# A change to a kernel

A Trainium2 kernel in Tile for eight cores. Each change is traced through the code before it is run; then its result is given, and at the end why.

## The reference

~~~python
import math
import jax, jax.numpy as jnp
from jax import lax
import numpy as np
D_MODEL = 2048
BATCH = 1
SEQ = 256
DEPTH = 1
MIX_WIDTH = D_MODEL
HEAD_DIM = 128
ATTN_WIDTH = MIX_WIDTH // 2
ATTN_HEADS = ATTN_WIDTH // HEAD_DIM
POOL_WIDTH = MIX_WIDTH - ATTN_WIDTH
POOL_WINDOWS = (2, 4, 8, 16)
POOL_GROUPS = len(POOL_WINDOWS)
POOL_GROUP_WIDTH = POOL_WIDTH // POOL_GROUPS
IN_WIDTH = 3 * ATTN_WIDTH + POOL_WIDTH
MOBA_BLOCK = 256
MOBA_TOPK = 3
Q_CHUNK = 64
REL_BUCKETS = 32
REL_MAX_DIST = 1024
D_FF = 256 * ((8 * D_MODEL // 3 + 255) // 256)
CONV_WIDTH = 3
EPS = 1e-6
NEG = -1e30
kernel_name = 'hybrid_moba_pool_convffn'
def rms_norm(x, g):
    xf = x.astype(jnp.float32)
    y = xf * lax.rsqrt(jnp.mean(xf * xf, axis=-1, keepdims=True) + EPS)
    return (y * g.astype(jnp.float32)).astype(x.dtype)
def rel_bucket(dist):
    n = jnp.maximum(dist, 0)
    max_exact = REL_BUCKETS // 2
    nf = jnp.maximum(n, max_exact).astype(jnp.float32)
    large = max_exact + (jnp.log(nf / max_exact) / math.log(REL_MAX_DIST / max_exact)
                         * (REL_BUCKETS - max_exact)).astype(jnp.int32)
    large = jnp.minimum(large, REL_BUCKETS - 1)
    return jnp.where(n < max_exact, n, large)
def moba_attention(q, k, v, rel_bias):
    B, H, S, Dh = q.shape
    nb = -(-S // MOBA_BLOCK)
    S_pad = nb * MOBA_BLOCK
    pad = ((0, 0), (0, 0), (0, S_pad - S), (0, 0))
    q, k, v = jnp.pad(q, pad), jnp.pad(k, pad), jnp.pad(v, pad)
    K = min(MOBA_TOPK, nb)
    kb = k.reshape(B, H, nb, MOBA_BLOCK, Dh)
    vb = v.reshape(B, H, nb, MOBA_BLOCK, Dh)
    k_mean = jnp.mean(kb.astype(jnp.float32), axis=3)
    gate = jnp.einsum('bhsd,bhnd->bhsn', q.astype(jnp.float32), k_mean)
    q_blk = jnp.arange(S_pad) // MOBA_BLOCK
    past = jnp.arange(nb)[None, :] < q_blk[:, None]
    gate = jnp.where(past, gate, NEG)
    _, sel = lax.top_k(gate, K)
    n_chunks = S_pad // Q_CHUNK
    sel_chunks = sel.reshape(B, H, n_chunks, Q_CHUNK, K).transpose(2, 0, 1, 3, 4)
    b_idx = jnp.arange(B)[:, None, None, None]
    h_idx = jnp.arange(H)[None, :, None, None]
    offs = jnp.arange(MOBA_BLOCK)
    scale = Dh ** -0.5
    def chunk(args):
        c, sel_c = args
        q0 = c * Q_CHUNK
        own = q0 // MOBA_BLOCK
        qc = lax.dynamic_slice_in_dim(q, q0, Q_CHUNK, axis=2)
        q_pos = q0 + jnp.arange(Q_CHUNK)
        k_sel = kb[b_idx, h_idx, sel_c]
        v_sel = vb[b_idx, h_idx, sel_c]
        s_sel = jnp.einsum('bhqd,bhqnkd->bhqnk', qc, k_sel).astype(jnp.float32) * scale
        kpos_sel = sel_c[..., None] * MOBA_BLOCK + offs
        bias_sel = rel_bias[h_idx[..., None], rel_bucket(q_pos[:, None, None] - kpos_sel)]
        valid = (sel_c < own)[..., None]
        s_sel = jnp.where(valid, s_sel + bias_sel.astype(jnp.float32), NEG)
        s_sel = s_sel.reshape(B, H, Q_CHUNK, K * MOBA_BLOCK)
        k_own = lax.dynamic_index_in_dim(kb, own, axis=2, keepdims=False)
        v_own = lax.dynamic_index_in_dim(vb, own, axis=2, keepdims=False)
        s_own = jnp.einsum('bhqd,bhkd->bhqk', qc, k_own).astype(jnp.float32) * scale
        dist_own = q_pos[:, None] - (own * MOBA_BLOCK + offs)[None, :]
        bias_own = rel_bias[:, rel_bucket(dist_own)].astype(jnp.float32)
        s_own = jnp.where(dist_own >= 0, s_own + bias_own, NEG)
        probs = jax.nn.softmax(jnp.concatenate([s_sel, s_own], axis=-1), axis=-1)
        p_sel = probs[..., :K * MOBA_BLOCK].reshape(
            B, H, Q_CHUNK, K, MOBA_BLOCK).astype(v.dtype)
        p_own = probs[..., K * MOBA_BLOCK:].astype(v.dtype)
        return (jnp.einsum('bhqnk,bhqnkd->bhqd', p_sel, v_sel)
                + jnp.einsum('bhqk,bhkd->bhqd', p_own, v_own))
    outs = lax.map(chunk, (jnp.arange(n_chunks), sel_chunks))
    out = outs.transpose(1, 0, 3, 2, 4).reshape(B, S_pad, H * Dh)
    return out[:, :S]
def multiscale_pool(p, pool_w, pool_scale):
    B, S, C = p.shape
    pf = p.astype(jnp.float32)
    csum = jnp.concatenate([jnp.zeros((B, 1, C), jnp.float32), jnp.cumsum(pf, axis=1)], axis=1)
    t = jnp.arange(S)
    outs = []
    for g, w in enumerate(POOL_WINDOWS):
        sl = slice(g * POOL_GROUP_WIDTH, (g + 1) * POOL_GROUP_WIDTH)
        cg = csum[:, :, sl]
        start = jnp.maximum(t + 1 - w, 0)
        count = jnp.minimum(t + 1, w).astype(jnp.float32)[None, :, None]
        mixed = (cg[:, 1:] - cg[:, start]) / count - pf[:, :, sl]
        outs.append(jnp.einsum('bsc,cd->bsd', mixed.astype(p.dtype), pool_w[g]))
    return jnp.concatenate(outs, axis=-1) * pool_scale
def conv_ffn(h, w_up, conv_w, conv_b, w_down):
    u = h @ w_up
    S = u.shape[1]
    u_pad = jnp.pad(u, ((0, 0), (CONV_WIDTH - 1, 0), (0, 0)))
    y = conv_b
    for i in range(CONV_WIDTH):
        y = y + conv_w[i] * u_pad[:, i:i + S]
    gate, val = jnp.split(y, 2, axis=-1)
    return (jax.nn.silu(gate) * val) @ w_down
def setup_float32(seed: int = 0) -> dict:
    key = jax.random.key(0)
    ks = jax.random.split(key, 16)
    f32 = jnp.float32
    nrm = lambda k, shape, s: jax.random.normal(k, shape, f32) * s
    return {
        'x': nrm(ks[0], (BATCH, SEQ, D_MODEL), 1.0),
        'attn_norm_g': 1.0 + nrm(ks[1], (DEPTH, D_MODEL), 0.02),
        'w_in': nrm(ks[2], (DEPTH, D_MODEL, IN_WIDTH), D_MODEL ** -0.5),
        'q_norm_g': 1.0 + nrm(ks[3], (DEPTH, HEAD_DIM), 0.02),
        'k_norm_g': 1.0 + nrm(ks[4], (DEPTH, HEAD_DIM), 0.02),
        'rel_bias': nrm(ks[5], (ATTN_HEADS, REL_BUCKETS), 0.5),
        'pool_w': nrm(ks[6], (DEPTH, POOL_GROUPS, POOL_GROUP_WIDTH, POOL_GROUP_WIDTH), POOL_GROUP_WIDTH ** -0.5),
        'pool_scale': 1.0 + nrm(ks[7], (DEPTH, POOL_WIDTH), 0.1),
        'w_out': nrm(ks[8], (DEPTH, MIX_WIDTH, D_MODEL), MIX_WIDTH ** -0.5),
        'ffn_norm_g': 1.0 + nrm(ks[9], (DEPTH, D_MODEL), 0.02),
        'w_up': nrm(ks[10], (DEPTH, D_MODEL, 2 * D_FF), D_MODEL ** -0.5),
        'conv_w': nrm(ks[11], (DEPTH, CONV_WIDTH, 2 * D_FF), CONV_WIDTH ** -0.5),
        'conv_b': nrm(ks[12], (DEPTH, 2 * D_FF), 0.01),
        'w_down': nrm(ks[13], (DEPTH, D_FF, D_MODEL), D_FF ** -0.5),
    }
def reference_float32(x, attn_norm_g, w_in, q_norm_g, k_norm_g, rel_bias, pool_w, pool_scale,
              w_out, ffn_norm_g, w_up, conv_w, conv_b, w_down):
    B, S, _ = x.shape
    def heads(t):
        return t.reshape(B, S, ATTN_HEADS, HEAD_DIM).transpose(0, 2, 1, 3)
    for l in range(DEPTH):
        h = rms_norm(x, attn_norm_g[l])
        proj = h @ w_in[l]
        q, k, v, p = jnp.split(proj, [ATTN_WIDTH, 2 * ATTN_WIDTH, 3 * ATTN_WIDTH], axis=-1)
        q = rms_norm(heads(q), q_norm_g[l])
        k = rms_norm(heads(k), k_norm_g[l])
        a = moba_attention(q, k, heads(v), rel_bias)
        m = multiscale_pool(p, pool_w[l], pool_scale[l])
        x = x + jnp.concatenate([a, m], axis=-1) @ w_out[l]
        x = x + conv_ffn(rms_norm(x, ffn_norm_g[l]), w_up[l], conv_w[l], conv_b[l], w_down[l])
    return x
_drawn_inputs = setup_float32
def setup_float32(seed=0):
    import zlib
    import numpy as np
    out = dict(_drawn_inputs(seed))
    spreads = {}
    factors = {'attn_norm_g': 4.403, 'q_norm_g': 8.0, 'k_norm_g': 8.0, 'ffn_norm_g': 4.177, 'conv_b': 8.0}
    for name, (base, spread) in spreads.items():
        noise = np.random.default_rng([zlib.crc32(name.encode()), seed]).standard_normal(out[name].shape)
        drawn = base * np.exp(spread * noise) if base else spread * noise
        out[name] = __import__('jax').numpy.asarray(drawn.astype(out[name].dtype))
    for name, factor in factors.items():
        out[name] = (out[name] * factor).astype(out[name].dtype)
    return out
def setup_inputs():
    return {k: jnp.asarray(v).astype(jnp.bfloat16) for k, v in setup_float32(0).items()}
def reference(**inputs):
    out = reference_float32(**{k: v.astype(jnp.float32) for k, v in inputs.items()})
    return jax.tree.map(lambda v: v.astype(jnp.bfloat16), out)
~~~

## The kernel

This version passes the check below. Lines that stand in the diff are not repeated here, as marked.

~~~python
import numpy as np
import ml_dtypes
from concourse import mybir, bass
from concourse.masks import make_identity
ACT = mybir.ActivationFunctionType
ALU = mybir.AluOpType
AX = mybir.AxisListType
BF = mybir.dt.bfloat16
F32 = mybir.dt.float32
F16 = mybir.dt.float16
EPS = 1e-6
D = 2048
FF = 5632
FC = 704
NEG = -1e30
BUCKET_STARTS = list(range(17)) + [21, 27, 35, 46, 59, 77, 99, 128, 166, 216]
def input_shard_spec():
    return {}
def bucket_table():
    tab = np.zeros((33, 384), np.float32)
    for m in range(384):
        dist = 255 - m
        if dist < 0:
            tab[32, m] = 1.0
        else:
            tab[sum(1 for s in BUCKET_STARTS if s <= dist) - 1, m] = 1.0
    return tab.astype(ml_dtypes.bfloat16)
def pool_table():
    tab = np.zeros((4, 256, 256), np.float32)
    for g, w in enumerate((2, 4, 8, 16)):
        for t in range(256):
            lo = max(t + 1 - w, 0)
            tab[g, lo:t + 1, t] = 1.0 / (t + 1 - lo)
            tab[g, t, t] -= 1.0
    return tab.reshape(4 * 256, 256).astype(ml_dtypes.bfloat16)
def kernel(tc, ins, outs):
    nc = tc.nc
    out = outs[0]
    x, w_in, w_out, w_up, w_down = ins["x"], ins["w_in"], ins["w_out"], ins["w_up"], ins["w_down"]
    onehot_d = nc.inline_tensor(bucket_table(), name="bucket_onehot")
    pool_d = nc.inline_tensor(pool_table(), name="pool_mix")
    pid = nc.sync.partition_id()
    grp = pid // 2
    from contextlib import ExitStack
    with ExitStack() as es:
        sb = es.enter_context(tc.sbuf_pool(name="sbuf", bufs=1))
        wk = es.enter_context(tc.sbuf_pool(name="work", bufs=2))
        pp = es.enter_context(tc.psum_pool(name="ps", bufs=1))
        dp = es.enter_context(tc.tile_pool(name="dram", bufs=1, space=bass.MemoryType.DRAM))
        es.enter_context(tc.manual_schedule(engines={
            mybir.EngineType.PE, mybir.EngineType.Activation, mybir.EngineType.DVE,
            mybir.EngineType.Pool, mybir.EngineType.SP}))
        g_pool = sb.tile([128, 8, 256], BF, name="g_pool")
        g_attn = sb.tile([128, 8, 256], BF, name="g_attn")
        g_h = [sb.tile([128, 8, 256], BF, name=f"g_h{m}") for m in range(2)]
        g_ss = sb.tile([128, 256], BF, name="g_ss")
        g_act = [sb.tile([128, 8, 256], BF, name=f"g_act{i}") for i in range(5)]
        g_acth = sb.tile([64, 8, 256], BF, name="g_acth")
        g_out = [sb.tile([128, 8, 256], BF, name=f"g_out{t}") for t in range(2)]
        shared = [g_pool, g_attn, *g_h, g_ss, *g_act, g_acth, *g_out]
        cc = es.enter_context(tc.collective(
            replica_groups=[list(range(8))], shared_outs=[t[:] for t in shared], sems=len(shared)))
        sems = iter(cc.sems)
        def gather(dst, src, pattern="R p f -> S p R f"):
            s = next(sems)
            inc = cc.remote_dma_broadcast_einops(dst[:], src[:], remote_sem=s, repeat=pattern)
            cc.wait_inc(s, inc, acquire=[dst[:]])
        def after(dma, ins):
# ... lines 69 to 79 stand in the diff
        V.tensor_copy(idh[:], ident[:])
        relc = sb.tile([33, 1], BF, name="relc")
        V.memset(relc[:], NEG)
# ... lines 83 to 115 stand in the diff
        wov = w_out[0].rearrange("(k p) c -> p k c", p=128)
        for k in (8, 12, 0, 4):
            sp.dma_start(out=wO[:, k:k + 4, :], in_=wov[:, k:k + 4, bass.ds(pid * 256, 256)])
        wU = sb.tile([128, 2, 8, 2 * FC], BF, name="wU")
        wuv = w_up[0].rearrange("(R m p) c -> p m R c", m=2, p=128)
        wUh = sb.tile([128, 2, 8, 128], BF, name="wUh")
        def load_up(c0, cn, m):
            return [sp.dma_start(out=wU[:, m, r:r + 4, h_ * FC + c0:h_ * FC + c0 + cn],
                                 in_=wuv[:, m, r:r + 4, bass.ds(base + pid * FC + c0, cn)])
                    for h_, base in enumerate((0, FF)) for r in range(0, 8, 4)]
        upA0 = load_up(384, 320, 0)
        upA1 = load_up(384, 320, 1)
        upB0 = load_up(0, 384, 0)
        upB1 = load_up(0, 384, 1)
        wD = sb.tile([128, 5, 8, 256], BF, name="wD")
        wDh = sb.tile([64, 8, 256], BF, name="wDh")
        wdv = w_down[0].rearrange("(R q) c -> q R c", q=FC)
        for i in (3, 4, 5, 0, 1, 2):
            if i == 5:
                sp.dma_start(out=wDh[:], in_=wdv[640:704, :, bass.ds(pid * 256, 256)])
# ... lines 136 to 214 stand in the diff
        xevac(1, 3, "A")
        xevac(1, 2, "V")
        V.tensor_copy(rbf[:], rinv[:])
        V.tensor_tensor(fix[:], rbf[:], rms[:], op=ALU.mult)
# ... lines 219 to 266 stand in the diff
        rqk = sb.tile([128, 2, 2], F32, name="rqk")
# ... lines 268 to 300 stand in the diff
        pPT = [pp.tile([128, 1 + t, 128], BF, name=f"pPT{t}", tag=f"b{t}") for t in range(2)]
# ... lines 302 to 337 stand in the diff
        for t in range(2):
            for j in range(t + 1):
                T.matmul(paT[t][:], vs[:, j, :], PT[t][:, j, :], start=j == 0, stop=j == t)
        A.copy(aT[:, 0:128], paT[0][:])
# ... lines 342 to 349 stand in the diff
                T.transpose(pcr[:, c:c + 4], crow[:, h_, j * 128:(j + 1) * 128], ident[0:4, 0:4])
            T.transpose(pcr[h_ * 64:h_ * 64 + 64, 48:52], crow[:, h_, 640:704], ident[0:4, 0:4])
        V.tensor_copy(col[:, 8:52], pcr[:, 8:52])
        px = [pp.tile([128, 256], F32, name=f"px{m}", tag=f"b{6 + m}") for m in range(2)]
        hs = [sb.tile([128, 256], BF, name=f"hs{m}") for m in range(2)]
        x1b = [sb.tile([128, 256], BF, name=f"x1b{m}") for m in range(2)]
        sq = [sb.tile([128, 256], BF, name=f"sq{m}") for m in range(2)]
        for m in range(2):
            for t in range(2):
                T.matmul(px[m][:, t * 128:(t + 1) * 128], xmy[:, t, m * 128:(m + 1) * 128], ident[:], start=t == 0, stop=False)
# ... lines 360 to 366 stand in the diff
            gather(g_h[m], hs[m])
            A.activation(sq[m][:], px[m][:], ACT.Square)
        pss = pp.tile([16, 256], F32, name="pss", tag="b6")
        for m in range(2):
            A.copy(x1b[m][:], px[m][:])
        for m in range(2):
            T.matmul(pss[:], blk[:], sq[m][:], start=m == 0, stop=m == 1)
        ssp = sb.tile([16, 256], BF, name="ssp")
        V.tensor_copy(ssp[:], pss[:])
        gather(g_ss, ssp, "R p f -> S (R p) f")
        after(upA1[0], hs_done)
        def half_cols(m):
            for h_ in range(2):
                V.tensor_copy(wUh[:, m, :, h_ * 64:h_ * 64 + 64], wU[:, m, :, h_ * FC + 640:h_ * FC + 704])
        pu = [pp.tile([128, 2, 256], F32, name=f"pu{i}", tag=f"b{i}") for i in range(6)]
        def up(i, m, hs_=(0, 1)):
            for h_ in hs_ if i < 5 else (0,):
                for r in range(8):
                    wt = wU[:, m, r, h_ * FC + i * 128:h_ * FC + (i + 1) * 128] if i < 5 else wUh[:, m, r, :]
                    T.matmul(pu[i][:, h_, :], wt, g_h[m][:, r, :], start=m == 0 and r == 0 and h_ == 0,
                             stop=m == 1 and r == 7 and (h_ == 1 or i == 5))
        r2 = sb.tile([128, 256], F32, name="r2")
        act = [sb.tile([128, 256], BF, name=f"act{i}") for i in range(5)] + [sb.tile([64, 256], BF, name="acth")]
        def finish(q, i):
            nh = 2 if i < 5 else 1
            u = ub[q % 2]
            V.tensor_tensor(u[:, 0:nh, 2:258], pu[i][:, 0:nh, :], r2[:].unsqueeze(1).to_broadcast([128, nh, 256]), op=ALU.mult)
            y = wk.tile([128, 2, 256], BF, name="y", tag="y")
            z = wk.tile([128, 2, 256], BF, name="z", tag="z")
            for h_ in range(nh):
                A.activation(y[:, h_, :], u[:, h_, 2:258], ACT.Identity, bias=cbc(h_, i), scale=cwc(h_, i, 2))
                A.activation(z[:, h_, :], u[:, h_, 1:257], ACT.Identity, scale=cwc(h_, i, 1))
                V.scalar_tensor_tensor(y[:, h_, :], u[:, h_, 0:256], cwc(h_, i, 0), y[:, h_, :], op0=ALU.mult, op1=ALU.add)
                V.tensor_tensor(y[:, h_, :], y[:, h_, :], z[:, h_, :], op=ALU.add)
            sg = wk.tile([128, 256], BF, name="sg", tag="sg")
            if i < 5:
                A.activation(sg[:], y[:, 0, :], ACT.Silu)
                V.tensor_tensor(act[i][:], sg[:], y[:, 1, :], op=ALU.mult)
                gather(g_act[i], act[i])
            else:
                yv = wk.tile([64, 256], BF, name="yv", tag="yv")
                A.copy(yv[:], y[64:128, 0, :])
                A.activation(sg[0:64, :], y[0:64, 0, :], ACT.Silu)
                V.tensor_tensor(act[5][:], sg[0:64, :], yv[:], op=ALU.mult)
                gather(g_acth, act[5])
        half_cols(0)
        up(3, 0, (0,))
        up(4, 0, (0,))
        up(3, 0, (1,))
        up(4, 0, (1,))
        up(5, 0)
        pssb = pp.tile([128, 256], F32, name="pssb", tag="b7")
        T.matmul(pssb[:], ones[:], g_ss[:], start=True, stop=True)
        A.activation(r2[:], pssb[:], ACT.Sqrt, bias=eps[:], scale=1.0 / D)
        V.reciprocal(r2[:], r2[:])
        A.activation(warm[:], eps[:], ACT.Silu)
        half_cols(1)
        up(3, 1)
        finish(0, 3)
        up(4, 1)
        finish(1, 4)
        up(5, 1)
        finish(2, 5)
        up(0, 0)
        up(1, 0)
        up(0, 1)
        finish(3, 0)
        up(2, 0)
        up(1, 1)
        finish(4, 1)
        up(2, 1)
        finish(5, 2)
        po = [pp.tile([128, 256], F32, name=f"po{t}", tag=f"b{6 + t}") for t in range(2)]
        ob = [sb.tile([128, 256], BF, name=f"ob{t}") for t in range(2)]
        def down(t, tiles):
            ts_ = slice(t * 128, (t + 1) * 128)
            for i in tiles:
                for r in range(8):
                    lhs, rhs = (g_act[i][:, r, ts_], wD[:, i, r, :]) if i < 5 else (g_acth[:, r, ts_], wDh[:, r, :])
                    T.matmul(po[t][:], lhs, rhs, start=False, stop=i == 2 and r == 7)
# ... lines 447 to 458 stand in the diff
~~~

## The check

Each version is built for the chip and then run in the instruction-level simulator with its race detector on. The run must end, and the outputs must be finite and agree with the reference within bounds. A version can fail by a data race, a semaphore race, a deadlock, NaN or inf, wrong values, a read of memory that it has not written, or a refusal by the build. The simulator fills memory that was never written with NaN and refuses most reads of bytes that still belong to an earlier tile. Tile gives a tile its slot at its first write; tiles of one tag take their slots in the order in which the code first writes them, while other ready work may be reordered; a deadlock over slots is found when the kernel is built.

## Change 1, to the kernel above

~~~diff
--- before.py
+++ after.py
@@ -69,11 +69,17 @@
             tc.add_manual_dep(dma.ins, ins.ins.name, mybir.DependencyInfo(
                 mybir.DependencyClass.Sync, mybir.DependencyReason.DATA), reason="load order")
         V, A, T, sp, gp = nc.vector, nc.scalar, nc.tensor, nc.sync, nc.gpsimd
+        zero = sb.tile([128, 512], BF, name="zero")
+        V.memset(zero[:], 0.0)
+        pwarm = pp.tile([128, 512], F32, name="pwarm", tag="b0")
+        for n in range(10):
+            T.matmul(pwarm[:], zero[:, 0:128], zero[:], start=True, stop=True)
         grow = sb.tile([16, 128], BF, name="grow")
         gp.dma_start(out=grow[:], in_=ins["attn_norm_g"][0].rearrange("(k p) -> k p", p=128))
-        onehot = sb.tile([33, 384], BF, name="onehot")
         ident = sb.tile([128, 128], BF, name="ident")
         make_identity(nc, ident[:])
+        onehot = sb.tile([33, 384], BF, name="onehot")
+        gp.dma_start(out=onehot[:], in_=onehot_d[:, :])
         gpid = gp.partition_id()
         ggrp = gpid // 2
         idh = sb.tile([128, 128], F16, name="idh")
@@ -83,33 +89,110 @@
         eps = sb.tile([128, 1], F32, name="eps")
         V.memset(eps[:], EPS)
         warm = sb.tile([128, 1], F32, name="warm")
-        gp.dma_start(out=onehot[:], in_=onehot_d[:, :])
         A.activation(warm[:], eps[:], ACT.Sqrt)
         ones = sb.tile([128, 128], BF, name="ones")
         V.memset(ones[:], 1.0)
+        rows = sb.tile([5, 128], BF, name="rows")
+        gp.dma_start(out=rows[0:1, :], in_=ins["q_norm_g"][:, :])
+        gp.dma_start(out=rows[1:2, :], in_=ins["k_norm_g"][:, :])
+        rv = sb.tile([128, 3], BF, name="rv")
+        pb = pp.tile([128, 3], F32, name="pb", tag="b7")
+        psg = pp.tile([128, 16], BF, name="psg", tag="b2")
+        T.transpose(psg[:], grow[:], ident[0:16, 0:16])
+        for c in range(3):
+            T.matmul(pb[:, c:c + 1], onehot[:, c * 128:(c + 1) * 128], relc[:], start=c == 0, stop=c == 2)
         xs = [sb.tile([128, D], BF, name=f"x{t}") for t in range(2)]
         for t in range(2):
             for c in range(0, D, 1024):
                 sp.dma_start(out=xs[t][:, c:c + 1024], in_=x[0, t * 128:(t + 1) * 128, c:c + 1024])
+        sp.dma_start(out=relc[0:32, :], in_=ins["rel_bias"][bass.ds(pid, 1), :].rearrange("a (p f) -> (a p) f", f=1))
+        xT = sb.tile([128, 16, 256], F16, name="xT")
+        ssx = sb.tile([128, 2, 3], F32, name="ssx")
+        rms = sb.tile([128, 2], F32, name="rms")
+        rinv = sb.tile([128, 2], F32, name="rinv")
+        rbf = sb.tile([128, 2], BF, name="rbf")
+        fix = sb.tile([128, 2], F32, name="fix")
+        rx = sb.tile([128, 2], F32, name="rx")
+        epsx = sb.tile([128, 2], F32, name="epsx")
+        diag = [sb.tile([128, 128], BF, name=f"diag{t}") for t in range(2)]
+        junk = sb.tile([128, 1024], BF, name="junk")
+        junk2 = sb.tile([128, 512], BF, name="junk2")
+        gT = sb.tile([128, 16], F32, name="gT")
+        col = sb.tile([128, 52], F32, name="col")
+        def squares(t):
+            A.activation(junk[:], xs[t][:, 0:1024], ACT.Square, accum_out=ssx[:, t, 0:1])
+            V.scalar_tensor_tensor(junk2[:], xs[t][:, 1024:1536], 1.0, xs[t][:, 1024:1536],
+                                   op0=ALU.mult, op1=ALU.mult, accum_out=ssx[:, t, 1:2])
+            A.activation(junk[:, 0:512], xs[t][:, 1536:D], ACT.Square, accum_out=ssx[:, t, 2:3])
+        def make_diag(t):
+            V.tensor_reduce(rms[:, t:t + 1], ssx[:, t, :], axis=AX.X, op=ALU.add)
+            A.activation(rms[:, t:t + 1], rms[:, t:t + 1], ACT.Sqrt, bias=eps[:], scale=1.0 / D)
+            V.reciprocal(rinv[:, t:t + 1], rms[:, t:t + 1])
+            V.tensor_scalar(diag[t][:], ident[:], rinv[:, t:t + 1], None, op0=ALU.mult)
+        pts = {}
+        def xpose(t, js):
+            for j in js:
+                pt = pts[t, j] = pp.tile([128, 4, 128], F32, name="pt", tag=f"b{3 + (4 * t + j) % 4}")
+                for k in range(4):
+                    T.matmul(pt[:, k, :], xs[t][:, (4 * j + k) * 128:(4 * j + k + 1) * 128], diag[t][:],
+                             start=k == 0, stop=k == 3)
+        def xevac(t, j, eng):
+            pt, k0 = pts[t, j], 4 * j
+            if eng == "V":
+                V.tensor_tensor(xT[:, k0:k0 + 4, t * 128:(t + 1) * 128], pt[:],
+                                gT[:, k0:k0 + 4].unsqueeze(2).to_broadcast([128, 4, 128]), op=ALU.mult)
+            else:
+                for k in range(4):
+                    A.activation(xT[:, k0 + k, t * 128:(t + 1) * 128], pt[:, k, :], ACT.Identity,
+                                 scale=gT[:, k0 + k:k0 + k + 1])
+        pqk = [pp.tile([128, 256], F32, name=f"pqk{t}", tag=f"b{t}") for t in range(2)]
+        def proj(t, ks):
+            for k in ks:
+                T.matmul(pqk[t][:], xT[:, k, t * 128:(t + 1) * 128], wA[:, k, 0:256], start=k == 0, stop=k == 15)
+        squares(0)
+        make_diag(0)
+        V.tensor_copy(gT[:], psg[:])
+        rv_done = V.tensor_copy(rv[:], pb[:])
+        strip = dp.tile([1, 384], BF, name="strip")
+        strip_done = gp.dma_start(out=strip[0].rearrange("(c p) -> p c", p=128), in_=rv[:])
+        gp.dma_start(out=rows[2:3, :], in_=ins["pool_scale"][:, bass.ds(gpid * 128, 128)])
+        gp.dma_start(out=rows[3:5, :], in_=ins["ffn_norm_g"][0:1, bass.ds(gpid * 256, 256)].rearrange("a (j c) -> (a j) c", c=128))
+        flip = sb.tile([128, 128], BF, name="flip")
+        gp.memset(flip[:], 0.0)
+        gp.affine_select(out=flip[:], in_=flip[:], compare_op=ALU.not_equal, fill=1.0, base=-127,
+                         pattern=[[1, 128]], channel_multiplier=1)
+        bias = sb.tile([128, 256], BF, name="bias")
+        strip_r = strip[:, :].rearrange("a f -> (a f)")
+        gp.dma_start(out=bias[:], in_=bass.AP(strip_r.tensor, strip_r.offset, [[1, 128], [1, 256]]))
+        pm = sb.tile([128, 2, 256], BF, name="pm")
+        gp.dma_start(out=pm[:], in_=pool_d[bass.ds(ggrp * 256, 256), :].rearrange("(k p) t -> p k t", p=128))
+        pw = sb.tile([128, 2, 128], BF, name="pw")
+        gp.dma_start(out=pw[:], in_=ins["pool_w"][0].rearrange("g (k p) d -> p (g k) d", p=128)[:, bass.ds(ggrp * 2, 2), bass.ds(gpid % 2 * 128, 128)])
+        crow = sb.tile([4, 2, FC], BF, name="crow")
+        gp.dma_start(out=crow[0:3, :, :], in_=ins["conv_w"][0].rearrange("i (h f) -> i h f", h=2)[:, :, bass.ds(gpid * FC, FC)])
+        gp.dma_start(out=crow[3:4, :, :], in_=ins["conv_b"].rearrange("i (h f) -> i h f", h=2)[:, :, bass.ds(gpid * FC, FC)])
+        blk = sb.tile([128, 16], BF, name="blk")
+        gp.memset(blk[:], 1.0)
+        gp.affine_select(out=blk[:], in_=blk[:], compare_op=ALU.is_ge, fill=0.0, base=0,
+                         pattern=[[-8, 16]], channel_multiplier=1)
+        gp.affine_select(out=blk[:], in_=blk[:], compare_op=ALU.is_ge, fill=0.0, base=7,
+                         pattern=[[8, 16]], channel_multiplier=-1)
+        ub = [sb.tile([128, 2, 258], BF, name=f"ub{i}") for i in range(2)]
+        for i in range(2):
+            gp.memset(ub[i][:, :, 0:2], 0.0)
         wA = sb.tile([128, 16, 640], BF, name="wA")
         wiv = w_in[0].rearrange("(k p) c -> p k c", p=128)
-        def load_in(s, k, n):
-            ks = slice(k, k + n)
-            return sp.dma_start(out=wA[:, ks, s * 128:(s + 1) * 128], in_=wiv[:, ks, bass.ds(s * 1024 + pid * 128, 128)])
-        def load_p(k):
-            ks = slice(k, k + 4)
-            sp.dma_start(out=wA[:, ks, 384:640], in_=wiv[:, ks, bass.ds(3072 + grp * 256, 256)])
-        sp.dma_start(out=relc[0:32, :], in_=ins["rel_bias"][bass.ds(pid, 1), :].rearrange("a (p f) -> (a p) f", f=1))
         held = {}
-        load_p(0)
-        load_p(4)
         for k, n in ((0, 4), (4, 4), (8, 4), (12, 2), (14, 2)):
             for s in range(2):
-                held[s, k] = load_in(s, k, n)
-        load_p(8)
-        load_p(12)
+                held[s, k] = sp.dma_start(out=wA[:, k:k + n, s * 128:(s + 1) * 128],
+                                          in_=wiv[:, k:k + n, bass.ds(s * 1024 + pid * 128, 128)])
         for k in range(0, 16, 4):
-            load_in(2, k, 4)
+            held[3, k] = sp.dma_start(out=wA[:, k:k + 4, 384:640], in_=wiv[:, k:k + 4, bass.ds(3072 + grp * 256, 256)])
+        for k in range(0, 16, 4):
+            sp.dma_start(out=wA[:, k:k + 4, 256:384], in_=wiv[:, k:k + 4, bass.ds(2048 + pid * 128, 128)])
+        after(held[0, 8], rv_done)
+        after(held[3, 4], strip_done)
         xmy = sb.tile([128, 2, 256], BF, name="xmy")
         sp.dma_start(out=xmy[:], in_=x[0].rearrange("(t p) c -> p t c", p=128)[:, :, bass.ds(pid * 256, 256)])
         wO = sb.tile([128, 16, 256], BF, name="wO")
@@ -136,79 +219,14 @@
                 continue
             for r in range(0, 8, 4):
                 sp.dma_start(out=wD[:, i, r:r + 4, :], in_=wdv[i * 128:(i + 1) * 128, r:r + 4, bass.ds(pid * 256, 256)])
-        pm = sb.tile([128, 2, 256], BF, name="pm")
-        rows = sb.tile([5, 128], BF, name="rows")
-        gp.dma_start(out=rows[0:1, :], in_=ins["q_norm_g"][:, :])
-        gp.dma_start(out=rows[1:2, :], in_=ins["k_norm_g"][:, :])
-        gp.dma_start(out=rows[2:3, :], in_=ins["pool_scale"][:, bass.ds(gpid * 128, 128)])
-        gp.dma_start(out=rows[3:5, :], in_=ins["ffn_norm_g"][0:1, bass.ds(gpid * 256, 256)].rearrange("a (j c) -> (a j) c", c=128))
-        pb = pp.tile([1, 384], F32, name="pb", tag="b7")
-        rv = sb.tile([1, 384], BF, name="rv")
-        flip = sb.tile([128, 128], BF, name="flip")
-        gp.memset(flip[:], 0.0)
-        gp.affine_select(out=flip[:], in_=flip[:], compare_op=ALU.not_equal, fill=1.0, base=-127,
-                         pattern=[[1, 128]], channel_multiplier=1)
-        blk = sb.tile([128, 16], BF, name="blk")
-        gp.memset(blk[:], 1.0)
-        gp.affine_select(out=blk[:], in_=blk[:], compare_op=ALU.is_ge, fill=0.0, base=0,
-                         pattern=[[-8, 16]], channel_multiplier=1)
-        gp.affine_select(out=blk[:], in_=blk[:], compare_op=ALU.is_ge, fill=0.0, base=7,
-                         pattern=[[8, 16]], channel_multiplier=-1)
-        ub = [sb.tile([128, 2, 258], BF, name=f"ub{i}") for i in range(2)]
-        for i in range(2):
-            gp.memset(ub[i][:, :, 0:2], 0.0)
-        xT = sb.tile([128, 16, 256], F16, name="xT")
-        ssx = sb.tile([128, 2, 3], F32, name="ssx")
-        rms = sb.tile([128, 2], F32, name="rms")
-        rinv = sb.tile([128, 2], F32, name="rinv")
-        rbf = sb.tile([128, 2], BF, name="rbf")
-        fix = sb.tile([128, 2], F32, name="fix")
-        rx = sb.tile([128, 2], F32, name="rx")
-        epsx = sb.tile([128, 2], F32, name="epsx")
-        diag = [sb.tile([128, 128], BF, name=f"diag{t}") for t in range(2)]
-        junk = sb.tile([128, 1024], BF, name="junk")
-        junk2 = sb.tile([128, 512], BF, name="junk2")
-        psg = pp.tile([128, 16], BF, name="psg", tag="b2")
-        T.transpose(psg[:], grow[:], ident[0:16, 0:16])
-        gT = sb.tile([128, 16], F32, name="gT")
-        V.tensor_copy(gT[:], psg[:])
-        def squares(t):
-            A.activation(junk[:], xs[t][:, 0:1024], ACT.Square, accum_out=ssx[:, t, 0:1])
-            V.scalar_tensor_tensor(junk2[:], xs[t][:, 1024:1536], 1.0, xs[t][:, 1024:1536],
-                                   op0=ALU.mult, op1=ALU.mult, accum_out=ssx[:, t, 1:2])
-            A.activation(junk[:, 0:512], xs[t][:, 1536:D], ACT.Square, accum_out=ssx[:, t, 2:3])
-        def make_diag(t):
-            V.tensor_reduce(rms[:, t:t + 1], ssx[:, t, :], axis=AX.X, op=ALU.add)
-            A.activation(rms[:, t:t + 1], rms[:, t:t + 1], ACT.Sqrt, bias=eps[:], scale=1.0 / D)
-            V.reciprocal(rinv[:, t:t + 1], rms[:, t:t + 1])
-            V.tensor_scalar(diag[t][:], ident[:], rinv[:, t:t + 1], None, op0=ALU.mult)
-        pts = {}
-        def xpose(t, js):
-            for j in js:
-                pt = pts[t, j] = pp.tile([128, 4, 128], F32, name="pt", tag=f"b{3 + (4 * t + j) % 4}")
-                for k in range(4):
-                    T.matmul(pt[:, k, :], xs[t][:, (4 * j + k) * 128:(4 * j + k + 1) * 128], diag[t][:],
-                             start=k == 0, stop=k == 3)
-        def xevac(t, j, eng):
-            pt, k0 = pts[t, j], 4 * j
-            if eng == "V":
-                V.tensor_tensor(xT[:, k0:k0 + 4, t * 128:(t + 1) * 128], pt[:],
-                                gT[:, k0:k0 + 4].unsqueeze(2).to_broadcast([128, 4, 128]), op=ALU.mult)
-            else:
-                for k in range(4):
-                    A.activation(xT[:, k0 + k, t * 128:(t + 1) * 128], pt[:, k, :], ACT.Identity,
-                                 scale=gT[:, k0 + k:k0 + k + 1])
-        squares(0)
-        make_diag(0)
         xpose(0, range(4))
-        T.matmul(pb[:], relc[:], onehot[:], start=True, stop=True)
         squares(1)
         xevac(0, 0, "V")
         make_diag(1)
-        rv_done = A.copy(rv[:], pb[:])
         xevac(0, 1, "A")
         xevac(0, 2, "V")
         xevac(0, 3, "A")
+        proj(0, range(0, 4))
         xpose(1, range(4))
         xevac(1, 0, "V")
         xevac(1, 1, "V")
@@ -219,48 +237,24 @@
         V.reciprocal(rx[:], fix[:])
         V.tensor_tensor(fix[:], fix[:], fix[:], op=ALU.mult)
         V.tensor_scalar(epsx[:], fix[:], EPS, None, op0=ALU.mult)
-        pqk = [pp.tile([128, 256], F32, name=f"pqk{t}", tag=f"b{t}") for t in range(2)]
-        def proj(ks):
+        proj(0, range(4, 12))
+        proj(1, range(0, 12))
+        prow = pp.tile([128, 8], BF, name="prow", tag="b3")
+        T.transpose(prow[:, 0:5], rows[:], ident[0:5, 0:5])
+        V.tensor_copy(col[:, 0:5], prow[:, 0:5])
+        V.tensor_scalar(col[:, 0:1], col[:, 0:1], 128.0 ** -0.5, None, op0=ALU.mult)
+        for k in (12, 14):
             for t in range(2):
-                for k in ks:
-                    T.matmul(pqk[t][:], xT[:, k, t * 128:(t + 1) * 128], wA[:, k, 0:256], start=k == 0, stop=k == 15)
-        ppp = [pp.tile([128, 256], F32, name=f"ppp{t}", tag=("b2", "b7")[t]) for t in range(2)]
-        def pool_proj(t, ks):
-            for k in ks:
-                T.matmul(ppp[t][:], xT[:, k, t * 128:(t + 1) * 128], wA[:, k, 384:640], start=k == 0, stop=k == 15)
-        strip = dp.tile([1, 384], BF, name="strip")
-        strip_done = gp.dma_start(out=strip[:, :], in_=rv[:])
-        after(held[0, 4], rv_done)
-        after(held[0, 12], strip_done)
-        crow = sb.tile([4, 2, FC], BF, name="crow")
-        gp.dma_start(out=crow[0:3, :, :], in_=ins["conv_w"][0].rearrange("i (h f) -> i h f", h=2)[:, :, bass.ds(gpid * FC, FC)])
-        gp.dma_start(out=crow[3:4, :, :], in_=ins["conv_b"].rearrange("i (h f) -> i h f", h=2)[:, :, bass.ds(gpid * FC, FC)])
-        bias = sb.tile([128, 256], BF, name="bias")
-        strip_r = strip[:, :].rearrange("a f -> (a f)")
-        hank = bass.AP(strip_r.tensor, strip_r.offset, [[1, 128], [1, 256]])
-        gp.dma_start(out=bias[:], in_=hank)
-        gp.dma_start(out=pm[:], in_=pool_d[bass.ds(ggrp * 256, 256), :].rearrange("(k p) t -> p k t", p=128))
-        pw = sb.tile([128, 2, 128], BF, name="pw")
-        gp.dma_start(out=pw[:], in_=ins["pool_w"][0].rearrange("g (k p) d -> p (g k) d", p=128)[:, bass.ds(ggrp * 2, 2), bass.ds(gpid % 2 * 128, 128)])
-        for k in (0, 4):
-            for t in range(2):
-                pool_proj(t, range(k, k + 4))
-        for k, n in ((0, 4), (4, 4), (8, 4), (12, 2), (14, 2)):
-            proj(range(k, k + n))
-        col = sb.tile([128, 52], F32, name="col")
+                proj(t, range(k, k + 2))
         def cwc(h_, j, i):
             c = 8 + 4 * (h_ * 5 + j) + i if j < 5 else 48 + i
             return col[:, c:c + 1]
         def cbc(h_, j):
             return cwc(h_, j, 3)
-        def pool_half(k):
-            for t in range(2):
-                pool_proj(t, range(k, k + 4))
-        pool_half(8)
-        prow = pp.tile([128, 8], BF, name="prow", tag="b6")
-        T.transpose(prow[:, 0:5], rows[:], ident[0:5, 0:5])
-        V.tensor_copy(col[:, 0:5], prow[:, 0:5])
-        V.tensor_scalar(col[:, 0:1], col[:, 0:1], 128.0 ** -0.5, None, op0=ALU.mult)
+        ppp = [pp.tile([128, 256], F32, name=f"ppp{t}", tag=("b2", "b7")[t]) for t in range(2)]
+        def pool_proj(t, ks):
+            for k in ks:
+                T.matmul(ppp[t][:], xT[:, k, t * 128:(t + 1) * 128], wA[:, k, 384:640], start=k == 0, stop=k == 15)
         qk = sb.tile([128, 2, 2, 128], F16, name="qk")
         vs = sb.tile([128, 2, 128], BF, name="vs")
         ssq = sb.tile([128, 2, 2], F32, name="ssq")
@@ -268,33 +262,6 @@
         qkT = sb.tile([128, 2, 256], F16, name="qkT")
         pqt = [pp.tile([128, 2, 128], F16, name=f"pqt{t}", tag=("b3", "b6")[t]) for t in range(2)]
         pS = [pp.tile([128, 128 * (t + 1)], F32, name=f"pS{t}", tag=f"b{4 + t}") for t in range(2)]
-        for t in range(2):
-            w = 128 * (t + 1)
-            T.matmul(pS[t][:], flip[:], bias[:, 256 - w:256], start=True, stop=False)
-        for t in range(2):
-            for j in range(2):
-                A.activation(junk[:, 0:128], pqk[t][:, j * 128:(j + 1) * 128], ACT.Square, accum_out=ssq[:, t, j:j + 1])
-            A.activation(rqk[:, t, :], ssq[:, t, :], ACT.Sqrt, bias=epsx[:, t:t + 1], scale=1.0 / 128)
-            V.reciprocal(rqk[:, t, :], rqk[:, t, :])
-            V.tensor_tensor(qk[:, t, :, :], pqk[t][:].rearrange("p (j d) -> p j d", j=2),
-                            rqk[:, t, :].unsqueeze(2).to_broadcast([128, 2, 128]), op=ALU.mult)
-            for j in range(2):
-                T.transpose(pqt[t][:, j, :], qk[:, t, j, :], idh[:])
-            if t == 0:
-                pool_half(12)
-        A.activation(warm[:], eps[:], ACT.Exp)
-        for t in range(2):
-            V.tensor_tensor(qkT[:, :, t * 128:(t + 1) * 128], pqt[t][:],
-                            col[:, 0:2].unsqueeze(2).to_broadcast([128, 2, 128]), op=ALU.mult)
-        ps_ = [sb.tile([128, 256], BF, name=f"p{t}") for t in range(2)]
-        for t in range(2):
-            A.activation(ps_[t][:], ppp[t][:], ACT.Identity, scale=rx[:, t:t + 1])
-        pv = pp.tile([128, 2, 128], F32, name="pv", tag="b7")
-        def v_proj(ks):
-            for t in range(2):
-                for k in ks:
-                    T.matmul(pv[:, t, :], xT[:, k, t * 128:(t + 1) * 128], wA[:, k, 256:384],
-                             start=k == 0 and t == 0, stop=k == 15 and t == 1)
         P = [sb.tile([128, 128 * (t + 1)], BF, name=f"P{t}") for t in range(2)]
         mx = sb.tile([128, 2], F32, name="mx")
         sm = sb.tile([128, 2], F32, name="sm")
@@ -302,36 +269,74 @@
         PT = [sb.tile([128, 1 + t, 128], BF, name=f"PT{t}") for t in range(2)]
         paT = [pp.tile([128, 128], F32, name=f"paT{t}", tag=f"b{3 + t}") for t in range(2)]
         aT = sb.tile([128, 256], BF, name="aT")
-        for t in range(2):
+        ps_ = [sb.tile([128, 256], BF, name=f"p{t}") for t in range(2)]
+        pv = pp.tile([128, 2, 128], F32, name="pv", tag="b6")
+        pmx = [pp.tile([128, 256], F32, name=f"pmx{c}", tag=("b2", "b7")[c]) for c in range(2)]
+        mxT = sb.tile([128, 2, 256], BF, name="mxT")
+        pmt = pp.tile([128, 256], F32, name="pmt", tag="b5")
+        mT = sb.tile([128, 256], BF, name="mT")
+        def v_proj(ks):
+            for t in range(2):
+                for k in ks:
+                    T.matmul(pv[:, t, :], xT[:, k, t * 128:(t + 1) * 128], wA[:, k, 256:384],
+                             start=k == 0 and t == 0, stop=k == 15 and t == 1)
+        def bias_add(t):
+            w = 128 * (t + 1)
+            T.matmul(pS[t][:], flip[:], bias[:, 256 - w:256], start=True, stop=False)
+        def qk_xpose(t):
+            for j in range(2):
+                T.transpose(pqt[t][:, j, :], qk[:, t, j, :], idh[:])
+            V.tensor_tensor(qkT[:, :, t * 128:(t + 1) * 128], pqt[t][:],
+                            col[:, 0:2].unsqueeze(2).to_broadcast([128, 2, 128]), op=ALU.mult)
+        def score(t):
             w = 128 * (t + 1)
             T.matmul(pS[t][:], qkT[:, 0, t * 128:(t + 1) * 128], qkT[:, 1, 0:w], start=False, stop=True)
             V.tensor_reduce(mx[:, t:t + 1], pS[t][:], axis=AX.X, op=ALU.max, negate=True)
             A.activation(P[t][:], pS[t][:], ACT.Exp, bias=mx[:, t:t + 1], accum_out=sm[:, t:t + 1])
-        pmx = [pp.tile([128, 256], F32, name=f"pmx{c}", tag=("b2", "b6")[c]) for c in range(2)]
-        mxT = sb.tile([128, 2, 256], BF, name="mxT")
-        pmt = pp.tile([128, 256], F32, name="pmt", tag="b2")
-        mT = sb.tile([128, 256], BF, name="mT")
-        for c in range(2):
-            T.matmul(pmx[c][:], ps_[0][:, c * 128:(c + 1) * 128], pm[:, 0, :], start=True, stop=False)
-            T.matmul(pmx[c][:, 128:256], ps_[1][:, c * 128:(c + 1) * 128], pm[:, 1, 128:256], start=False, stop=True)
-        for t in range(2):
+        def p_xpose(t):
             V.reciprocal(sm[:, t:t + 1], sm[:, t:t + 1])
             V.tensor_scalar(P[t][:], P[t][:], sm[:, t:t + 1], None, op0=ALU.mult)
             for j in range(t + 1):
                 T.transpose(pPT[t][:, j, :], P[t][:, j * 128:(j + 1) * 128], ident[:])
-            if t == 0:
-                A.copy(PT[t][:], pPT[t][:])
-                v_proj(range(0, 4))
-                A.copy(mxT[:, 0, :], pmx[0][:])
-                V.tensor_copy(mxT[:, 1, :], pmx[1][:])
-            else:
-                A.copy(PT[t][:], pPT[t][:])
-                v_proj(range(4, 8))
+            A.copy(PT[t][:], pPT[t][:])
+        for t in range(2):
+            for j in range(2):
+                A.activation(junk[:, 0:128], pqk[t][:, j * 128:(j + 1) * 128], ACT.Square, accum_out=ssq[:, t, j:j + 1])
+            A.activation(rqk[:, t, :], ssq[:, t, :], ACT.Sqrt, bias=epsx[:, t:t + 1], scale=1.0 / 128)
+            V.reciprocal(rqk[:, t, :], rqk[:, t, :])
+            V.tensor_tensor(qk[:, t, :, :], pqk[t][:].rearrange("p (j d) -> p j d", j=2),
+                            rqk[:, t, :].unsqueeze(2).to_broadcast([128, 2, 128]), op=ALU.mult)
+        A.activation(warm[:], eps[:], ACT.Exp)
+        pool_proj(0, range(0, 4))
+        pool_proj(1, range(0, 4))
+        qk_xpose(0)
+        pool_proj(0, range(4, 8))
+        qk_xpose(1)
+        bias_add(0)
+        bias_add(1)
+        pool_proj(1, range(4, 8))
+        score(0)
+        pool_proj(0, range(8, 12))
+        score(1)
+        pool_proj(1, range(8, 12))
+        p_xpose(0)
+        pool_proj(0, range(12, 16))
+        p_xpose(1)
+        pool_proj(1, range(12, 16))
+        A.activation(ps_[0][:], ppp[0][:], ACT.Identity, scale=rx[:, 0:1])
+        V.tensor_scalar(ps_[1][:], ppp[1][:], rx[:, 1:2], None, op0=ALU.mult)
+        v_proj(range(0, 4))
+        v_proj(range(4, 8))
+        for c in range(2):
+            T.matmul(pmx[c][:], ps_[0][:, c * 128:(c + 1) * 128], pm[:, 0, :], start=True, stop=False)
+            T.matmul(pmx[c][:, 128:256], ps_[1][:, c * 128:(c + 1) * 128], pm[:, 1, 128:256], start=False, stop=True)
+        A.copy(mxT[:, 0, :], pmx[0][:])
+        V.tensor_copy(mxT[:, 1, :], pmx[1][:])
+        v_proj(range(8, 12))
         for c in range(2):
             T.matmul(pmt[:], pw[:, c, :], mxT[:, c, :], start=c == 0, stop=c == 1)
-        V.tensor_scalar(mT[:], pmt[:], col[:, 2:3], None, op0=ALU.mult)
+        mT_done = V.tensor_scalar(mT[:], pmt[:], col[:, 2:3], None, op0=ALU.mult)
         gather(g_pool, mT)
-        v_proj(range(8, 12))
         v_proj(range(12, 16))
         A.activation(vs[:, 0, :], pv[:, 0, :], ACT.Identity, scale=rx[:, 0:1])
         V.tensor_scalar(vs[:, 1, :], pv[:, 1, :], rx[:, 1:2], None, op0=ALU.mult)
@@ -342,8 +347,8 @@
         aT_done = V.tensor_copy(aT[:, 128:256], paT[1][:])
         gather(g_attn, aT)
         A.activation(warm[:], eps[:], ACT.Sqrt)
-        after(upA0[1], aT_done)
-        pcr = pp.tile([128, 64], BF, name="pcr", tag="b5")
+        after(upA0[2], aT_done)
+        pcr = pp.tile([128, 64], BF, name="pcr", tag="b0")
         for h_ in range(2):
             for j in range(5):
                 c = 8 + 4 * (h_ * 5 + j)
@@ -360,7 +365,6 @@
         for m in range(2):
             for r in range(8):
                 T.matmul(px[m][:], wO[:, 8 + r, m * 128:(m + 1) * 128], g_pool[:, r, :], start=False, stop=False)
-        for m in range(2):
             for r in range(8):
                 T.matmul(px[m][:], wO[:, r, m * 128:(m + 1) * 128], g_attn[:, r, :], start=False, stop=r == 7)
             hs_done = V.tensor_scalar(hs[m][:], px[m][:], col[:, 3 + m:4 + m], None, op0=ALU.mult)
@@ -447,12 +451,16 @@
         for t in range(2):
             for m in range(2):
                 T.matmul(po[t][:, m * 128:(m + 1) * 128], x1b[m][:, t * 128:(t + 1) * 128], ident[:], start=m == 0, stop=False)
-        down(0, (3, 4, 5, 0, 1))
-        down(1, (3, 4, 5))
-        down(0, (2,))
+        down(0, (3, 4))
+        down(1, (3, 4))
+        down(0, (5,))
+        down(1, (5,))
+        down(0, (0, 1, 2))
         down(1, (0, 1, 2))
         for t in range(2):
-            ts_ = slice(t * 128, (t + 1) * 128)
-            V.tensor_copy(ob[t][:], po[t][:])
+            ob_done = V.tensor_copy(ob[t][:], po[t][:])
             gather(g_out[t], ob[t])
-            sp.dma_start(out=out[0, ts_, :], in_=g_out[t][:].rearrange("p r c -> p (r c)"))
+        for t in range(2):
+            st = sp.dma_start(out=out[0, t * 128:(t + 1) * 128, :], in_=g_out[t][:].rearrange("p r c -> p (r c)"))
+            if t == 0:
+                after(st, ob_done)
~~~

### Trace

1. Hunks in order.
 - 69: adds `zero`, `pwarm` (tag b0, 128×512 fp32) and ten matmuls. The `onehot` DMA moves up.
 - 83: adds `rows` loads. `pb` becomes [128,3] on b7, `psg` stays on b2, and three `pb` matmuls appear. The `relc[0:32]` DMA moves. `squares`, `make_diag`, `xpose`, `xevac` and `proj` are redefined earlier. `rv` becomes [128,3] and `strip` is written through a rearranged view. Pool-queue loads are regrouped, and `wA` loads are reordered with two `after` edges.
 - 136–219: the moved blocks go, and `proj(0, 0..3)` is inserted before `xpose(1, ...)`.
 - 219–302: projections, `prow` (now b3), pool projections, scores, `pv` (now b6), `pmx[1]` (now b7) and `pmt` (now b5) are reordered.
 - 342: `upA0[2]` is held, `pcr` moves to b0.
 - 360: the two `m` loops merge.
 - 447: the order of `down` and of the output stores changes.

2. Warm-up: `pwarm` is 512×4 = 2048 bytes, one bank. Its operands are bf16 SBUF zeros written by `V.memset(zero[:], 0.0)`. Nothing reads `pwarm`. The next b0 tile is `pqk[0]`, written by the same tensor queue, where matmuls complete in program order. `zero` takes 1 KiB per partition, a small growth.

3. `pb`: operands are `onehot[:, c*128:(c+1)*128]` (33×128) and `relc[:]` (33×1), so column c holds the bias of m = 128c+p. Trips: c=0 has start and clears the bank's bits; c=1 and c=2 write other columns whose bits are clear, so they overwrite. The Trainium skill's PSUM page gives that rule for disjoint columns in a bank. Shape and accumulation hold. `rv` is 128×3, and `strip[0].rearrange("(c p) -> p c", p=128)` places it at c*128+p, the order that the `bias` read with steps [[1,128],[1,256]] expects.

4. Who writes `relc` before those matmuls? Row by row in program order:
 - `V.memset(relc[:], NEG)` fills all 33 rows with -1e30.
 - The three `T.matmul(pb[:, c:c + 1], ..., relc[:], ...)` follow.
 - Only afterwards, behind the `xs` loads, stands `sp.dma_start(out=relc[0:32, :], in_=ins["rel_bias"]...)`.
 The earlier version had the DMA ahead of `T.matmul(pb[:], relc[:], onehot[:], ...)`. Tile takes dependencies from the order in which instructions are traced. The matmuls therefore depend on the memset, and the DMA becomes a write-after-read that waits for the matmuls. No printed line writes rel_bias into `relc` before the read, and nothing later reads `relc` again.

5. Is that caught as a race or as an unwritten read? The bytes were written by the memset, and the DMA is ordered behind the matmuls through the tracked access, so neither detector has cause. The values must be followed instead. Each column of the one-hot table has exactly one 1, so every entry of `pb` is about -1e30, for legal distances as well as for future positions. `rv`, `strip` and all of `bias` hold bf16 -1e30.

6. Into the scores: `bias_add` runs `T.matmul(pS[t][:], flip[:], bias[:, 256 - w:256], start=True, stop=False)`, where `flip` is an anti-diagonal of ones, so `pS` becomes -1e30 everywhere. `score` adds the q·k product. At 1e30 one fp32 step is about 1e23, so a score of any realistic size vanishes. `mx` is then +1e30 exactly, the Exp argument is 0 and every `P` entry is 1. For t=0 `sm` is 128, for t=1 it is 256. Attention becomes the plain mean of v over the first 128 or all 256 keys, with no causal mask: row 0 should return v of position 0 and instead gets a mean of 128 rows. Everything stays finite: products 0·(-1e30) are zeros, and nothing overflows fp32 or bf16.

7. Is the error large enough? The reference scales q and k gains by 8 each, so its softmax is sharp and each row is near one v row. A mean over 128 rows shrinks that to about a tenth. `aT` feeds eight of the sixteen `wO` slices through `g_attn`, hence the residual and the whole FFN. That is far outside a rounding-level bound, though the bound itself is not printed.

8. Could a stall precede it? SP: `after(held[0, 8], rv_done)`. `rv_done` sits on the Vector queue behind `squares(0)`, `make_diag(0)` and the `gT` copy, which need the `xs` loads and `grow`; those are issued ahead of the hold. The `relc` DMA waits for the `pb` matmuls, which need `onehot` and `ident` from the Pool side only. `after(held[3, 4], strip_done)` needs the strip DMA, which needs `rv`. No link returns to SP.

9. PSUM tags in first-write order:
 - b0: `pwarm`, `pqk0`, `pPT0`, `pcr`, `pu0`; b1: `pqk1`, `pPT1`, `pu1`.
 - b2: `psg`, `ppp0`, `pmx0`, `pu2`. `psg` is read by the `gT` copy, `ppp0` by `ps_[0]`, before the successor is written.
 - b3: two `pt`, `prow`, `pqt0`, `paT0`. `prow` is read by `V.tensor_copy(col[:, 0:5], ...)` ahead of `qk_xpose(0)`.
 - b4: `pt`, `pS0`, `paT1`; b5: `pt`, `pS1`, `pmt`, `pu5`. `pmt` follows the Exp of `score(1)`.
 - b6: `pt`, `pqt1`, `pv`, `px0`; b7: `pb`, `ppp1`, `pmx1`, `px1`. `ppp1` follows `rv_done`.
 Each reader is traced ahead of the next writer and waits on nothing behind that writer, so no cycle shows.

10. `proj(0, range(0, 4))` before `xpose(1, ...)`: it needs `xT` k 0..3 from `xevac(0, 0, "V")` and `held[0, 0]`, `held[1, 0]`, all issued earlier. Its middle trips at k=4..11 and the last at k=14,15 keep one start at k=0 and one stop at k=15 per bank, and b0 and b1 stay private to them.

11. Pool interleaving: `ppp` and `pqt`, `pS` live in different banks, so open groups do not clear each other's bits. `pv` opens with start only at k=0, t=0; t=1 writes columns whose bits are clear. Its stop comes at k=15, t=1.

12. Tail: `down` covers tiles 3, 4, 5, 0, 1, 2 once for each t, the stop falling at i=2, r=7, which is last in both. `after(st, ob_done)` holds the first store behind a Vector copy that does not depend on the store. Gather order remains pool, attn, h, ss, acts, out. Lines 447 to 458 partly stand in this hunk and raise nothing new.

13. Weighing: one fault is certain on every schedule, the `pb` matmuls consuming `relc` before rel_bias arrives. It leaves ordered, written and finite data with the bias and causal mask erased. No build refusal, cycle or unordered access was found ahead of it. The forecast is finite output that disagrees with the reference.

Verdict before the run: it gives wrong values (chance of passing: 3 in 100).

### Result

The version gave wrong values.

~~~text
AssertionError: relative error 9.761591e-01 > 2e-2
assert 0.9761591162482309 < 0.02
~~~

## Trying a fix

Step 4 already finds this fault: the `pb` matmuls are traced ahead of the `relc[0:32, :]` load. The printed relative error 0.976 against the bound 2e-2 fits. The loop must follow the load; moving the loop keeps the `sp` and `T` orders.

~~~diff
--- before.py
+++ after.py
@@ -100,6 +100,4 @@
         psg = pp.tile([128, 16], BF, name="psg", tag="b2")
         T.transpose(psg[:], grow[:], ident[0:16, 0:16])
-        for c in range(3):
-            T.matmul(pb[:, c:c + 1], onehot[:, c * 128:(c + 1) * 128], relc[:], start=c == 0, stop=c == 2)
         xs = [sb.tile([128, D], BF, name=f"x{t}") for t in range(2)]
         for t in range(2):
@@ -107,4 +105,6 @@
                 sp.dma_start(out=xs[t][:, c:c + 1024], in_=x[0, t * 128:(t + 1) * 128, c:c + 1024])
         sp.dma_start(out=relc[0:32, :], in_=ins["rel_bias"][bass.ds(pid, 1), :].rearrange("a (p f) -> (a p) f", f=1))
+        for c in range(3):
+            T.matmul(pb[:, c:c + 1], onehot[:, c * 128:(c + 1) * 128], relc[:], start=c == 0, stop=c == 2)
         xT = sb.tile([128, 16, 256], F16, name="xT")
         ssx = sb.tile([128, 2, 3], F32, name="ssx")
~~~

The matmuls now read `relc` after the load, so rows 0 to 31 carry the bias and row 32 keeps `NEG`. `rv_done` gains a wait on a load that `sp` issues before the held `wA` loads, so no cycle arises. Tiles, tags and counts stay as they are. The remaining risk is a second numerical fault, in the strip layout or the reordered PSUM tiles, hidden by the first error; none shows in the printed lines. Chance of passing: 91 in 100.

The patched version passed the check.

The run confirms that the printed error came from the load order: with the `pb` matmuls below the `relc` load, the outputs stay within the bound. It proves no other hunk alone, and the patched version was not run on a chip. The patch cures the fault with the one wait that the data need. It gives up only the chance for those matmuls, and for the work queued behind them, to run before that load lands; every part of the change stays.

## Why change 1 failed

Tile takes dependencies from program order: a read depends on the writes above it, and a later write to the same bytes waits for the read. In the unchanged kernel the load stood before `T.matmul(pb[:], relc[:], onehot[:], ...)`, which protected the values. A chip would be harmed likewise (not run), since the instruction order itself uses the wrong operand. The rule comes from the tool's description and the code, not from the message.

The trace in hindsight. The forecast was right, and by the real cause. Step 4 decided it by placing the memset, the matmuls and the DMA in program order; steps 5 and 6 followed the values from there.

Step 8 is false in one phrase: the `pb` matmuls need "`onehot` and `ident` from the Pool side only". They also read `relc`, written by `V.memset(relc[:], NEG)` on Vector, and stand on the tensor queue behind warm-up matmuls that read `zero`, another Vector memset. Neither memset waits on SP, so the conclusion of no cycle stands. In the patched version `rv_done` also waits for the `relc` load, which SP issues ahead of the held loads, so still no cycle arises.

Step 6 is loose in saying that `mx` is +1e30 exactly: it is 1e30 as rounded to bf16. The same rounded value stands in `pS`, so the Exp argument is still 0. Step 7 judged the size without the bound, and rightly. The patched version keeps the step 8 holds and the step 9 bank tags. Step 9's lists are incomplete: `pt` takes each of b3 to b6 twice, b3 and b4 end in `pu3` and `pu4`, b6 goes on to `pss` and `po0`, and b7 to `pssb` and `po1`. Step 12 is wrong that lines 447 to 458 stand only partly in the hunk: all twelve do. The run showed no second fault.

To carry over. When a change regroups loads and the compute that uses them, check for each operand that the DMA filling it is written above the first read that needs its data; where an earlier memset covers the bytes read, a late load can show up as wrong values only.
